# A change to a kernel

A Trainium2 kernel in Tile for eight cores. Each change is traced through the code before it is run; then its result is given, and at the end why.

## The inputs

From the reference program:

~~~python
D_MODEL = 2048
BATCH = 1
SEQ = 256
DEPTH = 1
PLE_DIM = 256
R_HEADS = 16
R_HEAD = 64
R_WIDTH = R_HEADS * R_HEAD
DECAY_LORA = 64
AAA_LORA = 64
GATE_LORA = 160
R_GN_EPS = 64e-5
RWKV_COLS = 3 * R_WIDTH + DECAY_LORA + AAA_LORA + GATE_LORA
M_HEADS = 8
M_QK = 64
M_V = 128
M_WIDTH = M_HEADS * M_V
CONV_K = 4
CHUNK = 128
M_NORM_EPS = 1e-6
MLSTM_COLS = 2 * M_HEADS * M_QK + 2 * M_WIDTH + 2 * M_HEADS
GATE_COLS = 2 * D_MODEL
IN_COLS = RWKV_COLS + MLSTM_COLS + GATE_COLS
N_GROUPS = 4
EXPERTS_PER_GROUP = 8
N_EXPERTS = N_GROUPS * EXPERTS_PER_GROUP
TOP_K = 2
D_EXPERT = 512
MOE_BLOCK = 128
LN_EPS = 1e-5
ALPHA = (2 * DEPTH) ** 0.25
BETA = (8 * DEPTH) ** -0.25
kernel_name = 'hybrid_rwkv7_mlstm_hmoe_block'
F32 = jnp.float32
~~~

The reference program's inputs, by name, type and shape, before any split over the cores:

~~~text
x: bfloat16 [1, 256, 2048]
p: bfloat16 [1, 1, 256, 256]
w_in: bfloat16 [1, 2048, 10544]
mu_shift: bfloat16 [1, 3360]
w0: bfloat16 [1, 1024]
w_w2: bfloat16 [1, 64, 1024]
a0: bfloat16 [1, 1024]
w_a2: bfloat16 [1, 64, 1024]
w_g2: bfloat16 [1, 160, 1024]
k_k: bfloat16 [1, 1024]
k_a: bfloat16 [1, 1024]
r_k: bfloat16 [1, 16, 64]
lnx_w: bfloat16 [1, 1024]
lnx_b: bfloat16 [1, 1024]
conv_w: bfloat16 [1, 4, 1024]
conv_b: bfloat16 [1, 1024]
i_bias: bfloat16 [1, 8]
f_bias: bfloat16 [1, 8]
mh_w: bfloat16 [1, 1024]
b_gate: bfloat16 [1, 4096]
w_br: bfloat16 [1, 1024, 2048]
w_bm: bfloat16 [1, 1024, 2048]
w_out: bfloat16 [1, 2048, 2048]
ln1_w: bfloat16 [1, 2048]
ln1_b: bfloat16 [1, 2048]
w_rg: bfloat16 [1, 2048, 4]
b_rg: bfloat16 [1, 4]
w_re: bfloat16 [1, 2048, 32]
b_re: bfloat16 [1, 32]
w_gate: bfloat16 [1, 32, 2048, 512]
w_up: bfloat16 [1, 32, 2048, 512]
w_down: bfloat16 [1, 32, 512, 2048]
w_pg: bfloat16 [1, 2048, 2048]
w_ple: bfloat16 [1, 256, 2048]
ln2_w: bfloat16 [1, 2048]
ln2_b: bfloat16 [1, 2048]
~~~

## The kernel

This version passes the check below. Parts that the changes do not touch are left out, as marked.

~~~python
import math
import contextlib
import concourse.bass as bass
import concourse.tile as tile
from concourse import mybir
F32 = mybir.dt.float32
BF = mybir.dt.bfloat16
U8 = mybir.dt.uint8
I32 = mybir.dt.int32
ACT = mybir.ActivationFunctionType
ALU = mybir.AluOpType
AX = ("core_a", "core_b", "hbm")
RG = [list(range(8))]
ALPHA = 2.0 ** 0.25
CDEC = 0.5 * math.exp(-0.5)
CAP = 64
NR = 17
def input_shard_spec():
    return {
        "w_w2": (None, None, AX), "w_a2": (None, None, AX), "w_g2": (None, None, AX),
        "w0": (None, AX), "a0": (None, AX), "k_k": (None, AX), "k_a": (None, AX),
        "lnx_w": (None, AX), "lnx_b": (None, AX), "r_k": (None, AX, None),
        "i_bias": (None, AX), "f_bias": (None, AX), "mh_w": (None, AX),
        "w_br": (None, None, AX), "w_bm": (None, None, AX), "w_out": (None, None, AX),
        "w_pg": (None, None, AX), "w_ple": (None, None, AX),
        "w_gate": (None, AX, None, None), "w_up": (None, AX, None, None),
        "w_down": (None, AX, None, None),
    }
def kernel(tc, ins, outs):
    nc = tc.nc
    V, S, G, PE, SY = nc.vector, nc.scalar, nc.gpsimd, nc.tensor, nc.sync
    ds = bass.ds
    pid = SY.partition_id()
    pid_g = G.partition_id()
    pid_v = V.partition_id()
    es = contextlib.ExitStack()
    with es:
        P = es.enter_context(tc.sbuf_pool(name="pers", bufs=1))
        RW = es.enter_context(tc.sbuf_pool(name="ring", bufs=11))
        PS = es.enter_context(tc.psum_pool(name="ps", bufs=4))
        QS = es.enter_context(tc.psum_pool(name="qs", bufs=2))
        GS = es.enter_context(tc.psum_pool(name="gs", bufs=2))
        esA = contextlib.ExitStack()
        W = esA.enter_context(tc.sbuf_pool(name="stage1", bufs=1))
        W2 = esA.enter_context(tc.sbuf_pool(name="stage1r", bufs=2))
        _n = [0]
        def ps(shape, dt=F32, pool=None):
            _n[0] += 1
            if pool is not None:
                return pool.tile(shape, dt, tag="q", name=f"ps{_n[0]}")
            return PS.tile(shape, dt, tag="ps", name=f"ps{_n[0]}")
        def sb(shape, dt, name, pool=P, tag=None):
            if tag:
                return pool.tile(shape, dt, name=name, tag=tag)
            return pool.tile(shape, dt, name=name)
        moe_ring = [None, 0]
        def ring(n=4096):
            _n[0] += 1
            if moe_ring[0] is not None:
                c = moe_ring[1]
                moe_ring[1] += 1
                if c in (10, 11, 22, 23):
                    return moe_ring[0].tile([128, n], BF, tag="w2", name=f"rw{_n[0]}")
            return RW.tile([128, n], BF, tag="w", name=f"rw{_n[0]}")
        def tt(out, a, b, op, eng=V):
            return eng.tensor_tensor(out=out, in0=a, in1=b, op=op)
        def ts(out, a, s1, s2, o0, o1=None, eng=V):
            if o1 is None:
                return eng.tensor_scalar(out=out, in0=a, scalar1=s1, scalar2=None, op0=o0)
            return eng.tensor_scalar(out=out, in0=a, scalar1=s1, scalar2=s2, op0=o0, op1=o1)
        def stt(out, a, s, b, o0, o1):
            return V.scalar_tensor_tensor(out=out, in0=a, scalar=s, in1=b, op0=o0, op1=o1)
        def act(out, in_, func, bias=None, scale=None):
            kw = {}
            if bias is not None:
                kw["bias"] = bias
            if scale is not None:
                kw["scale"] = scale
            return S.activation(out=out, in_=in_, func=func, **kw)
        def mm(out, lhsT, rhs, start, stop):
            PE.matmul(out, lhsT, rhs, start=start, stop=stop)
        nhalf = sb([128, 4], F32, "nhalf")
        V.memset(nhalf[:], -0.5)
        def rsqrt(name, out, x, n, eps, op=ALU.add, pool=None):
            xe = sb([128, n], F32, name + "xe", pool or W)
            ts(xe[:], x, eps, None, op)
            return tt(out, xe[:], nhalf[:, 0:n], ALU.pow, G)
# ... lines 88 to 90 left out
        idn = sb([128, 128], BF, "idn")
# ... lines 92 to 102 left out
        S.dma_start(out=prow[3:5, :], in_=ins["mu_shift"][0, 3072:3328].rearrange("(a b) -> a b", a=2))
        S.dma_start(out=prow[0:3, :], in_=ins["mu_shift"][0, 0:3072].rearrange("(a b) -> a b", a=3)[:, ds(S.partition_id() * 128, 128)])
        S.dma_start(out=wwa[0:64, :], in_=ins["w_w2"][0])
        S.dma_start(out=wwa[64:128, :], in_=ins["w_a2"][0])
# ... lines 107 to 124 left out
        def rowb(name, src, n):
            t = sb([128, n], BF, name)
            G.dma_start(out=t[:], in_=src.partition_broadcast(128))
            return t
# ... lines 129 to 131 left out
        def wcols(dst, col, n, q=4):
            for j in range(0, 16, q):
                SY.dma_start(out=dst[:, j:j + q, :], in_=w_in[0, j * 128:(j + q) * 128, ds(col, n)].rearrange("(j p) c -> p j c", p=128))
        LW = 288
# ... lines 136 to 196 left out
        V.tensor_copy(out=iot2[:], in_=io_t[:])
        V.tensor_copy(out=ios[:], in_=io_s[:])
        idf = sb([128, 128], F32, "idf")
        V.tensor_copy(out=idf[:], in_=idn[:])
# ... lines 201 to 211 left out
        V.tensor_copy(out=xr[:], in_=xr_i[:])
# ... lines 213 to 218 left out
        V.tensor_copy(out=cmask[:, 1, :], in_=gtm[:])
# ... lines 220 to 229 left out
        V.tensor_copy(out=MM0[:].rearrange("p c h t -> p (c h) t"), in_=idn[:].unsqueeze(1).to_broadcast([128, 4, 128]))
        V.tensor_copy(out=MT0[:].rearrange("p c h t -> p (c h) t"), in_=idn[:].unsqueeze(1).to_broadcast([128, 4, 128]))
        ET = sb([128, 2, 3, 2, 128], BF, "ET", W)
        T3 = sb([128, 2, 3, 2, 128], BF, "T3", W)
        KR = sb([128, 2, 2, 2, 128], BF, "KR", W)
# ... lines 235 to 237 left out
        def busy(n, after):
            p = ps([128, 512], pool=QS)
            with tc.issue_after(after.ins):
                for _ in range(n):
                    mm(p[:], idn[:], wpl[:].rearrange("p a b -> p (a b)"), True, True)
        def proj(w, c0, n, pool=None, after=None):
            if after is not None:
                with tc.issue_after(after.ins):
                    return proj(w, c0, n, pool)
            p = ps([n, 256], pool=pool)
            for j in range(16):
                wj = w[j // 8][:, j % 8, c0:c0 + n] if isinstance(w, list) else w[:, j, c0:c0 + n]
                last_mm[0] = PE.matmul(p[:], wj, xT[:, j, :], start=j == 0, stop=j == 15)
            return p
        def shift(name, p, mu, om_, n, odt=F32):
            rot = name in ("wa", "g1", "g2")
            zp = sb([n, 257], F32, name + "zp", W2, tag="zp")
            V.memset(zp[:, 0:1], 0.0)
            act(zp[:, 1:257], p, ACT.Copy, scale=mu)
            z = sb([n, 256], odt, name + "z", W2 if rot else W, tag="zt" if rot else None)
            stt(z[:], p, om_, zp[:, 0:256], ALU.mult, ALU.add)
            return z
        def shifti(name, p, i, odt=F32):
            return shift(name, p[:], cols[:, i:i + 1], omu[:, i:i + 1], 128, odt)
# ... lines 262 to 266 left out
        V.tensor_copy(out=cols[:], in_=pcol[:])
# ... lines 268 to 285 left out
        V.tensor_copy(out=wain[64:128, :], in_=zwa[64:128, :])
# ... lines 287 to 289 left out
            xc = sb([128, 2, 256], F32, "xc", tag="xc")
# ... lines 291 to 303 left out
        V.tensor_copy(out=rnx[:], in_=rnt[:].unsqueeze(2).to_broadcast([128, 4, 64]))
        Q = sb([128, 257], F32, "Q", W)
        V.memset(Q[:, 0:1], 0.0)
        V.tensor_tensor_scan(out=Q[:, 1:257], data0=th[:], data1=ones[:], initial=0.0, op0=ALU.add, op1=ALU.add)
# ... lines 308 to 328 left out
        def c2(a):
            return a.rearrange("p (c t) -> p c t", c=2)
        LT = [sb([128, 2, 128], BF, f"LT{c}", W) for c in range(2)]
# ... lines 332 to 348 left out
        MM = [MM0[:, c] for c in range(2)]
        MT = [MT0[:, c] for c in range(2)]
# ... lines 351 to 419 left out
        S.copy(out=vT[:], in_=p[:])
        BK = sb([128, 2, 128], BF, "BK", W)
# ... lines 422 to 424 left out
        S.copy(out=BK[:], in_=p[:])
# ... lines 426 to 445 left out
        V.tensor_copy(out=bon[:], in_=p[:])
# ... lines 447 to 451 left out
        for c in range(2):
# ... lines 453 to 463 left out
            U = sb([128, 2, 64], BF, f"U{c}", W)
# ... lines 465 to 501 left out
        lf = ea
        stt(lf[:], zf[:], 0.0, ea[:], ALU.min, ALU.subtract)
        Fc = sb([1, 256], F32, "Fc", W)
        V.tensor_tensor_scan(out=Fc[:], data0=ones[0:1, :], data1=lf[:], initial=0.0, op0=ALU.mult, op1=ALU.add)
        rows = sb([1, 3, 256], F32, "rows", W)
        tt(rows[:, 0, :], irow[:], Fc[:], ALU.subtract)
        V.tensor_tensor_scan(out=rows[:, 1, :], data0=ones[0:1, :], data1=rows[:, 0, :], initial=-3.0e38, op0=ALU.mult, op1=ALU.max)
        tt(rows[:, 2, :], Fc[:], rows[:, 1, :], ALU.add)
        pqk = proj(wqk, 0, 128, GS)
        zc = sb([128, 259], F32, "zc", W, tag="t_t2")
        V.memset(zc[:, 0:3], 0.0)
# ... lines 513 to 519 left out
        ct = sb([128, 256], F32, "ct", W, tag="t_rnx")
        act(ct[:], ca[:], ACT.Tanh, scale=0.5)
        stt(ct[:], ct[:], 1.0, ca[:], ALU.add, ALU.mult)
        mq = sb([64, 256], BF, "mq", W)
        mk_ = sb([64, 256], BF, "mk_", W)
        act(mq[:], ct[0:64, :], ACT.Copy, scale=0.5)
        act(mk_[:], ct[64:128, :], ACT.Copy, scale=0.0625)
        pg = ps([128, 2, 128], pool=QS)
        for t in range(2):
            mm(pg[:, t, :], sg1[:, t * 128:(t + 1) * 128], wgg[:, 0, :], True, False)
            mm(pg[:, t, :], sg2[:, t * 128:(t + 1) * 128], wgg[0:32, 1, :], False, True)
        lwg = sb([128, 2, 128], F32, "lwg", W)
        bvg = sb([128, 2, 128], F32, "bvg", W)
        tt(lwg[:], pg[:], lnxw[:].unsqueeze(1).to_broadcast([128, 2, 128]), ALU.mult)
        tt(bvg[:], pg[:], bvf, ALU.mult)
        yTr = [sb([128, 128], BF, f"yTr{t}") for t in range(2)]
        for t in range(2):
# ... lines 537 to 547 left out
            for h in range(2):
                stt(yn[:, h, :], yp[:, h, :], mv[:, h, 0:1], lw_h[:, h, :], ALU.subtract, ALU.mult)
            yb = sb([128, 2, 64], BF, f"yb{t}", W)
            for h in range(2):
                stt(yb[:, h, :], yn[:, h, :], rs[:, h:h + 1], bv_h[:, h, :], ALU.mult, ALU.add)
            p = ps([128, 128], BF)
            PE.transpose(p[:], yb[:].rearrange("p a b -> p (a b)"), idn[:])
            S.copy(out=yTr[t][:], in_=p[:])
        yall = sb([128, 4096], BF, "yall", tag="B")
        yma = yall[:, 0:2048].rearrange("p (r t) -> p r t", r=8)
# ... lines 558 to 562 left out
        def bcast(i, every, mine, **kw):
            n = cc.remote_dma_broadcast_einops(every, mine, remote_sem=cc.sems[i], **kw)
            sent = nc.cur_bb.bb.instructions[-1]
            cc.wait_inc(cc.sems[i], n, acquire=[every])
            return sent
# ... lines 568 to 574 left out
        for t in range(2):
            p = ps([128, 256], pool=GS)
            for j in range(16):
                last_vo = PE.matmul(p[:], xT[:, j, t * 128:(t + 1) * 128], wvo[:, j, :, :].rearrange("p a b -> p (a b)"), start=j == 0, stop=j == 15)
            act(om[:, t, :], p[:, 128:256], ACT.Tanh, scale=0.5)
            V.tensor_copy(out=Vm[:, t, 0:128], in_=p[:, 0:128])
        for t in range(2):
            stt(om[:, t, :], om[:, t, :], 1.0, mhh[:], ALU.add, ALU.mult)
        pM = ps([128, 256], pool=QS)
        pc = ps([128, 2, 2], pool=QS)
# ... lines 585 to 590 left out
        V.tensor_copy(out=gcol[:, 0, :], in_=pc[:, 0, :])
        act(gcol[:, 1, :], pc[:, 1, :], ACT.Exp, scale=-1.0)
        ts(gcol[:, 1, :], gcol[:, 1, :], 1e18, None, ALU.min)
        exs = []
        for s_, t0_, n in ((0, 0, 256), (1, 128, 128)):
            ex = sb([128, n], F32, f"ex{s_}", W, tag="t_av" if s_ == 0 else "t_io3")
            act(ex[:], pM[:, t0_:t0_ + n], ACT.Exp, bias=gcol[:, 0, s_:s_ + 1], scale=-1.0)
            G.affine_select(out=ex[:, 0:128], in_=ex[:, 0:128], pattern=[[1, 128]], compare_op=ALU.is_ge, fill=0.0, base=0, channel_multiplier=-1)
            exs.append(ex)
        ST = sb([128, 3, 128], BF, "ST", W)
# ... lines 601 to 614 left out
        for t in range(2):
            st = sb([128, 6], F32, f"mst{t}", W)
            V.bn_stats(out=st[:], in_=pn_[:, t, 0:128])
            V.bn_aggr(out=mv[:, t, :], in_=st[:])
        stt(den[:, 0, :], den[:, 1, :], 1e-6, mv[:, :, 1], ALU.mult, ALU.add)
        with tc.issue_after(sent_y):
            rsqrt("rm", den[:, 1, :], den[:, 0, :], 2, 1e-37, ALU.max)
        hm = sb([128, 2, 128], F32, "hm", W)
        yb = sb([128, 2, 128], BF, "ymb", W)
        for t in range(2):
            stt(hm[:, t, :], pn_[:, t, 0:128], mv[:, t, 0:1], om[:, t, :], ALU.subtract, ALU.mult)
        for t in range(2):
            ts(yb[:, t, :], hm[:, t, :], den[:, 1, t:t + 1], None, ALU.mult)
        p = ps([128, 2, 128], BF, pool=QS)
        for t in range(2):
            ym_t = PE.transpose(p[:, t, :], yb[:, t, :], idn[:])
        S.copy(out=yTm[:], in_=p[:].rearrange("p a b -> p (a b)"))
        gt = sb([128, 2, 2, 256], F32, "gt", tag="gt")
        for q in (1, 0):
            for j in range(2):
                p = proj(wg[q], 128 * j, 128, GS, None if q else ym_t)
                act(gt[:, q, j, :], p[:], ACT.Tanh, bias=hb[:, 2 * q + j:2 * q + j + 1], scale=0.5)
        sent_ym = bcast(0, yma, yTm[:], repeat="R p t -> S p R t")
        esA.close()
        moe_ring[0] = es.enter_context(tc.sbuf_pool(name="ring2", bufs=2, reuse_waits="tile"))
        W = es.enter_context(tc.sbuf_pool(name="stage2", bufs=1, reuse_waits="tile"))
# ... lines 641 to 643 left out
        for t in range(2):
            p = ps([128, 2, 128])
            for j in range(2):
                for c in range(8):
                    with tc.issue_after(ym_t.ins):
                        mm(p[:, j, :], wb[:, 0, c, 128 * j:128 * j + 128], yra[t][:, c, :], c == 0, c == 7)
            stt(u1[:, t], gt[:, 0, :, t * 128:(t + 1) * 128], 1.0, p[:], ALU.add, ALU.mult)
        for t in range(2):
            p = ps([128, 2, 128])
            for j in range(2):
                for c in range(8):
                    last_mix = PE.matmul(p[:, j, :], wb[:, 1, c, 128 * j:128 * j + 128], yma[:, c, t * 128:(t + 1) * 128], start=c == 0, stop=c == 7)
            stt(u2[:, t], gt[:, 1, :, t * 128:(t + 1) * 128], 1.0, p[:], ALU.add, ALU.mult)
            last_mt = tt(mixT[t][:], u1[:, t], u2[:, t], ALU.add)
            bcast(3 + t, mal[:, t], mixT[t][:], repeat="R p a t -> S p R a t")
        x1m = [sb([128, 134], F32, f"x1m{t}", W) for t in range(2)]
        for t in range(2):
# ... lines 661 to 664 left out
            xq = x1m[t][:, 0:128].bitcast(BF)
            stt(xq, p[:], 0.5, xc[:, t, :], ALU.mult, ALU.add)
            V.bn_stats(out=x1m[t][:, 128:134], in_=xq)
            bcast(5 + t, x1a[:, t], x1m[t][:], repeat="R p f -> S p R f")
# ... lines 669 to 678 left out
        for d, s in ((wrs, wrt), (brs, brt)):
            for o, n, c in ((0, 4, 0), (4, 8, og * 8 + 4), (12, 4, pid_g * 4 + 4), (16, 1, og)):
                G.tensor_copy(out=d[..., o:o + n], in_=s[..., ds(c, n)])
        p = ps([128, 32], BF, pool=QS)
        PE.transpose(p[:], lrow[:], idn[0:32, 0:32])
        l1 = sb([128, 2, 16], F32, "l1")
        V.tensor_copy(out=l1[:].rearrange("p a b -> p (a b)"), in_=p[:])
        l1b = sb([128, 16, 2], BF, "l1b")
        V.tensor_copy(out=l1b[:].rearrange("p j a -> p a j"), in_=p[:].rearrange("p (a j) -> p a j", a=2))
        onb = sb([128, 128], BF, "onb")
        V.memset(onb[:], 1.0)
        wrb = sb([128, 16, NR], BF, "wrb", W)
        tt(wrb[:], wrs[:], l1[:, 1, :].unsqueeze(2).to_broadcast([128, 16, NR]), ALU.mult)
        tt(wrs[:], wrs[:], l1[:, 0, :].unsqueeze(2).to_broadcast([128, 16, NR]), ALU.mult)
        prc = ps([128, 2, NR], pool=QS)
        for q, w_ in ((0, wrb), (1, wrs)):
# ... lines 695 to 708 left out
        with tc.issue_after(last_mt.ins):
            for j in range(16):
                ts(wpg[:, j, :], wpg[:, j, :], l1[:, 0, j:j + 1], None, ALU.mult)
        ppT = sb([128, 2, 256], BF, "ppT", W, tag="y20")
        p = ps([128, 2, 2, 128], BF, pool=QS)
        for j in range(2):
            for t in range(2):
                with tc.issue_after(last_mix.ins):
                    PE.transpose(p[:, j, t, :], pp[:, t, 128 * j:128 * j + 128], idn[:])
        act(ppT[:].rearrange("p a b -> p (a b)"), p[:].rearrange("p a t b -> p (a t b)"), ACT.Copy, scale=0.5)
        busy(4, last_mix)
        pls2 = sb([128, 2, 256], BF, "pls2", W)
        p = ps([128, 2, 256], pool=QS)
        for a in range(2):
            for j in range(2):
                with tc.issue_after(last_wo.ins):
                    last_pl = PE.matmul(p[:, a, :], wpl[:, j, a * 128:(a + 1) * 128], ppT[:, j, :], start=j == 0, stop=j == 1)
        S.copy(out=pls2[:], in_=p[:])
        busy(5, last_pl)
        xh = sb([128, 2, 2048], BF, "xh", W, tag="xh")
        x1T = sb([128, 16, 256], BF, "x1T", W, tag="x1T")
        OH = sb([128, 2, 4, CAP], BF, "OH", W)
        OHw = sb([128, 2, 4, CAP], BF, "OHw", W)
        OHT = sb([128, 2, 256], BF, "OHT", W)
        own = sb([128, 2, 4], F32, "own", W)
        mo = sb([128, 2, 4], BF, "mo", W)
        mv = sb([128, 2, 2], F32, "l1mv", W)
# ... lines 736 to 740 left out
        rk = sb([128, 2, 4], F32, "rk", W)
        pple = [ps([128, 256], pool=GS) for _ in range(2)]
        def ple(t, a):
            for j in range(16):
                mm(pple[a][:, t * 128:(t + 1) * 128], wpg[:, j, a * 128:(a + 1) * 128], x1T[:, j, t * 128:(t + 1) * 128], j == 0, j == 15)
        prt = ps([128, 2, NR], pool=QS)
        prk = ps([128, 2, 4], pool=QS)
        for t in range(2):
# ... lines 749 to 752 left out
            for q in range(4):
                p = ps([128, 4, 128], BF)
                for j in range(4):
                    PE.transpose(p[:, j, :], x1a[:, t, 2 * q + j // 2, (j % 2) * 64:(j % 2) * 64 + 64].bitcast(BF), idn[:])
                last_cp = (V.tensor_copy if q % 2 else S.copy)(out=x1T[:, 4 * q:4 * q + 4, t * 128:(t + 1) * 128], in_=p[:])
            for j in range(16):
                last_rt = PE.matmul(prt[:, t, :], x1T[:, j, t * 128:(t + 1) * 128], wrs[:, j, :], start=j == 0, stop=j == 15)
            with tc.issue_after(last_rt.ins):
                ple(0, t)
            with tc.issue_after(last_cp.ins):
                ts(xh[:, t, :].rearrange("p (a b) -> p a b", a=8), x1a[:, t, :, 0:128].bitcast(BF), mv[:, t, 0:1], l1r[:, t:t + 1], ALU.subtract, ALU.mult)
            stt(lg[:, t, :], rcc[:, 1, :], mv[:, t, 0:1], prt[:, t, :], ALU.mult, ALU.add)
            stt(lg[:, t, :], lg[:, t, :], l1r[:, t:t + 1], rcc[:, 0, :], ALU.mult, ALU.add)
            V.tensor_reduce(out=gm[:, t:t + 1], in_=lg[:, t, 0:4], axis=mybir.AxisListType.X, op=ALU.max)
            V.max(out=t8[:, t, :], in_=lg[:, t, 4:12])
            tt(gsel[:, t:t + 1], lg[:, t, 16:17], gm[:, t:t + 1], ALU.is_ge)
            last_mo = stt(mo[:, t, :], lg[:, t, 12:16], t8[:, t, 1:2], gsel[:, t:t + 1].to_broadcast([128, 4]), ALU.is_ge, ALU.mult)
            ts(rk[:, t], mo[:, t], -4096.0, 4096.0, ALU.mult, ALU.add)
        for t in range(2):
# ... lines 772 to 775 left out
        for t in range(2):
            with tc.issue_after(last_mo.ins):
                tt(rk[:, t], rk[:, t], prk[:, t], ALU.add)
                tt(OH[:, t], iot2[:, 0:CAP].unsqueeze(1).to_broadcast([128, 4, CAP]), rk[:, t].unsqueeze(2).to_broadcast([128, 4, CAP]), ALU.is_equal)
        with tc.issue_after(prk_mm.ins):
            ple(1, 0)
        lw1 = sb([128, 2, 2, 256], BF, "lw1", W)
        lw2 = sb([128, 2, 2, 256], BF, "lw2", W)
        with tc.issue_after(pow_l.ins):
            for dst, names in ((lw1, ("ln1_w", "ln1_b")), (lw2, ("ln2_w", "ln2_b"))):
                for q, nm in enumerate(names):
                    for g in range(4):
                        G.dma_start(out=dst[32 * g:32 * g + 32, q], in_=ins[nm][0, :].rearrange("(d g c) -> g d c", d=2, g=4)[g].partition_broadcast(32))
        XsT = sb([128, 16, 4 * CAP], BF, "XsT", tag="C")
        for j2 in range(8):
            p = ps([128, 2, 4 * CAP])
            for a in range(2):
                j = 2 * j2 + a
                for t in range(2):
                    last_g = PE.matmul(p[:, a, :], xh[:, t, j * 128:(j + 1) * 128], OH[:, t].rearrange("p a b -> p (a b)"), start=t == 0, stop=t == 1)
            for a in range(2):
                j = 2 * j2 + a
                if j2 % 2:
                    last_xs = ts(XsT[:, j, :], p[:, a, :], l1[:, 0, j:j + 1], l1[:, 1, j:j + 1], ALU.mult, ALU.add)
                else:
                    act(XsT[:, j, :], p[:, a, :], ACT.Identity, bias=l1[:, 1, j:j + 1], scale=l1[:, 0, j:j + 1])
        with tc.issue_after(last_g.ins):
            ple(1, 1)
        sgs = [sb([128, 256], F32, f"sg{a}", W, tag=f"sg{a}") for a in range(2)]
        for a in range(2):
            S.copy(out=sgs[a][:], in_=pple[a][:])
        late = contextlib.ExitStack()
        late.enter_context(tc.issue_after(last_xs.ins))
        pcn = ps([1, 4], pool=QS)
        for t in range(2):
            mm(pcn[:], onb[:, 0:1], mo[:, t, :], t == 0, t == 1)
        cnt = sb([1, 12], F32, "cnt", W)
        flg = sb([1, 1], I32, "flg", W)
        stt(cnt[:, 0:4], pcn[:], CAP + 0.5, bits[:], ALU.is_gt, ALU.mult)
        ts(cnt[:, 4:8], pcn[:], 128.5, 16.0, ALU.is_gt, ALU.mult)
        tt(cnt[:, 0:4], cnt[:, 0:4], cnt[:, 4:8], ALU.add)
        V.tensor_reduce(out=cnt[:, 8:9], in_=cnt[:, 0:4], axis=mybir.AxisListType.X, op=ALU.add)
        V.tensor_copy(out=flg[:], in_=cnt[:, 8:9])
        c4 = sb([128, 2, 8], F32, "c4", W)
        ge = sb([128, 2, 4], F32, "ge", W)
        tt(ge[:], lg[:, :, 0:4], gm[:].unsqueeze(2).to_broadcast([128, 2, 4]), ALU.subtract)
        act(ge[:], ge[:], ACT.Exp)
        el = sb([128, 2, 5], F32, "el", W)
        tt(el[:, :, 0:4], lg[:, :, 12:16], t8[:, :, 0:1].to_broadcast([128, 2, 4]), ALU.subtract)
        tt(el[:, :, 4:5], t8[:, :, 1:2], t8[:, :, 0:1], ALU.subtract)
        act(el[:], el[:], ACT.Exp)
        V.tensor_reduce(out=c4[:, :, 0:1], in_=ge[:], axis=mybir.AxisListType.X, op=ALU.add)
        stt(c4[:, :, 1:2], el[:, :, 4:5], 1.0, c4[:, :, 0:1], ALU.add, ALU.mult)
        ts(c4[:, :, 1:2], c4[:, :, 1:2], 2.0, None, ALU.mult)
        V.reciprocal(out=c4[:, :, 2:3], in_=c4[:, :, 1:2])
        tt(own[:], el[:, :, 0:4], c4[:, :, 2:3].to_broadcast([128, 2, 4]), ALU.mult)
        for t in range(2):
            tt(OHw[:, t], OH[:, t], own[:, t, :].unsqueeze(2).to_broadcast([128, 4, CAP]), ALU.mult)
        late.close()
        def onehots():
            for pr in range(2):
                p = ps([128, 2, 128], BF, pool=QS)
                for t in range(2):
                    PE.transpose(p[:, t, :], OHw[:, t, 2 * pr:2 * pr + 2, :].rearrange("p a b -> p (a b)"), idn[:])
                S.copy(out=OHT[:, pr, :], in_=p[:].rearrange("p a b -> p (a b)"))
        ET_ = mybir.EngineType
        CE = (ET_.PE, ET_.Activation, ET_.DVE)
        def onehot(dst, e, s0, n):
            for t in range(2):
                tt(dst[:, t, :], iot2[:, s0:s0 + n], rk[:, t, e:e + 1].to_broadcast([128, n]), ALU.is_equal)
        H2 = sb([128, 4, 4, 64], BF, "H2o", W)
        ho = sb([128, 2, 256], BF, "ho", W)
        OH2T = sb([128, 4, 256], BF, "OH2T", W)
        povf = sb([128, 2, 8, 256], BF, "povf", W)
        with tc.issue_after(sent_ym):
            G.memset(povf[:].rearrange("p a b c -> p (a b c)"), 0.0)
        def swish(h_, gate, up, w):
            th_ = sb([128, 512], F32, "tho", W, tag="xo")
            act(th_[:, 0:w], gate, ACT.Tanh, scale=0.5)
            stt(th_[:, 0:w], th_[:, 0:w], 1.0, gate, ALU.add, ALU.mult)
            tt(h_, th_[:, 0:w], up, ALU.mult)
        def flip(dst, h_, n):
            p = ps([128, 4, n], BF, pool=QS)
            for f in range(4):
                PE.transpose(p[:, f, :], h_[:, f * 128:(f + 1) * 128], idn[0:n, 0:n])
            S.copy(out=dst, in_=p[:])
        def weighted(oh, e, dst, n):
            for t in range(2):
                tt(oh[:, t, :], oh[:, t, :], own[:, t, e:e + 1].to_broadcast([128, n]), ALU.mult)
            p = ps([128, 256], pool=GS)
            for r0 in range(0, 128, n):
                for t in range(2):
                    mm(p[r0:r0 + n, t * 128:(t + 1) * 128], oh[:, t, :], idn[:], True, True)
            V.tensor_copy(out=dst, in_=p[:])
        def over(e, wts):
            xo = sb([128, 16, 64], BF, f"xo{e}", W, tag="xo")
            for h in range(2):
                p = ps([128, 8, 64], pool=QS)
                for jj in range(8):
                    j = 8 * h + jj
                    for t in range(2):
                        mm(p[:, jj, :], xh[:, t, j * 128:(j + 1) * 128], oh4[:, t, e, :], t == 0, t == 1)
                if h:
                    for jj in range(8):
                        j = 8 + jj
                        act(xo[:, j, :], p[:, jj, :], ACT.Identity, bias=l1[:, 1, j:j + 1], scale=l1[:, 0, j:j + 1])
                else:
                    tt(xo[:, 0:8, :], p[:], l1[:, 0, 0:8].unsqueeze(2).to_broadcast([128, 8, 64]), ALU.mult)
                    tt(xo[:, 0:8, :], xo[:, 0:8, :], l1[:, 1, 0:8].unsqueeze(2).to_broadcast([128, 8, 64]), ALU.add)
            pg = [ps([128, 256], pool=GS) for _ in range(2)]
            for q in range(2):
                for j in range(16):
                    for h in range(2):
                        mm(pg[q][64 * h:64 * h + 64, :], xo[:, j, :], wts[q][j // 8][:, j % 8, 256 * h:256 * h + 256], j == 0, j == 15)
            swish(ho[:, e % 2, :], pg[0][:], pg[1][:], 256)
        def over_down(e, dh, wd):
            if dh == 0:
                p = ps([128, 2, 2, 64], BF, pool=QS)
                for b in range(2):
                    PE.transpose(p[:, b].rearrange("p a s -> p (a s)"), ho[:, e % 2, b * 128:(b + 1) * 128], idn[:])
                S.copy(out=H2[:, e].rearrange("p (a b) s -> p a b s", a=2), in_=p[:].rearrange("p b a s -> p a b s"))
            y2 = sb([128, 512], BF, f"y2{e}{dh}", W, tag=f"y2{dh}")
            py = ps([128, 512], pool=QS)
            for f in range(4):
                for n in range(2):
                    mm(py[64 * n:64 * n + 64, :], H2[:, e, f, :], wd[:, f, n * 512:(n + 1) * 512], f == 0, f == 3)
            V.tensor_copy(out=y2[:, 0:256], in_=py[:, 0:256])
            S.copy(out=y2[:, 256:512], in_=py[:, 256:512])
            for i2 in (0, 2, 1, 3):
                hs = slice(64 * (i2 // 2), 64 * (i2 // 2) + 64)
                p = ps([128, 2, 256], pool=GS if i2 % 2 else QS)
                o = povf[:, dh, 2 * i2:2 * i2 + 2, :]
                for a in range(2):
                    i = 2 * (i2 % 2) + a
                    if i2 % 2:
                        mm(p[:, a, :], idn[:], o[:, a, :], True, False)
                    mm(p[:, a, :], y2[hs, i * 128:(i + 1) * 128], OH2T[hs, e, :], i2 % 2 == 0, True)
                if i2 % 2:
                    S.copy(out=o, in_=p[:])
                else:
                    tt(o, p[:], o, ALU.add)
        pall = sb([128, 2, 8, 8, 32], BF, "pall", tag="A")
        fin = sb([128, 8, 2, 256], BF, "fin", tag="B")
        plea = sb([128, 8, 2, 32], BF, "plea")
        blk2 = contextlib.ExitStack()
        cc = blk2.enter_context(tc.collective(replica_groups=RG, sems=5, shared_outs=[pall[:], fin[:], plea[:]]))
        H = [sb([128, 4, CAP], BF, f"H{e}", W) for e in range(4)]
        oh4 = sb([128, 2, 4, 64], BF, "oh4", W)
        for t in range(2):
            with tc.issue_after(last_xs.ins):
                tt(oh4[:, t], iot2[:, 64:128].unsqueeze(1).to_broadcast([128, 4, 64]), rk[:, t].unsqueeze(2).to_broadcast([128, 4, 64]), ALU.is_equal)
        def over_onehots():
            ohw4 = sb([128, 2, 4, 64], BF, "ohw4", W, tag="own2")
            for t in range(2):
                tt(ohw4[:, t], oh4[:, t], own[:, t, :].unsqueeze(2).to_broadcast([128, 4, 64]), ALU.mult)
            for e in range(4):
                p = ps([128, 256], pool=GS)
                for r0 in (0, 64):
                    for t in range(2):
                        with tc.issue_after(last_gu[0].ins):
                            mm(p[r0:r0 + 64, t * 128:(t + 1) * 128], ohw4[:, t, e, :], idn[:], True, True)
                S.copy(out=OH2T[:, e, :], in_=p[:])
        def load_gu(e, nm):
            res = []
            for h in range(2):
                r_ = ring()[:].rearrange("p (j c) -> p j c", c=512)
                for j in range(8):
                    SY.dma_start(out=r_[:, j, :], in_=ins[nm][0, e, (8 * h + j) * 128:(8 * h + j + 1) * 128, :])
                res.append(r_)
            return res
        def swiglu(dst, pg, name, n):
            th_ = sb([128, 4, n], F32, name, W, tag=name)
            act(th_[:], pg[:, 0], ACT.Tanh, scale=0.5)
            stt(th_[:], th_[:], 1.0, pg[:, 0], ALU.add, ALU.mult)
            return tt(dst, th_[:], pg[:, 1], ALU.mult)
        last_gu = [None]
        last_sw = [last_xs]
        regs = []
        def gate_up(e):
            wts = [load_gu(e, "w_gate"), load_gu(e, "w_up")]
            def run(dst, x, name):
                pg = ps([128, 2, 4, CAP])
                with tc.issue_after(last_sw[0].ins):
                    for q in range(2):
                        for f in range(4):
                            for j in range(16):
                                last_gu[0] = PE.matmul(pg[:, q, f, :], wts[q][j // 8][:, j % 8, f * 128:(f + 1) * 128], x(j), start=j == 0, stop=j == 15)
                last_sw[0] = swiglu(dst, pg, name, CAP)
            run(H[e][:], lambda j: XsT[:, j, e * CAP:(e + 1) * CAP], "sth")
            if e == 0:
                with tc.issue_after(last_gu[0].ins):
                    regs.append(nc.values_load(flg[0:1, 0:1], engines=CE, min_val=0, max_val=79))
            with tc.issue_after(last_sw[0].ins), tc.If((regs[0] & (1 << e)) > 0):
                over(e, wts)
            if e == 0:
                with tc.issue_after(last_gu[0].ins):
                    regs.append(nc.values_load(flg[0:1, 0:1], engines=CE + (ET_.Pool,), min_val=0, max_val=79))
        Y = sb([128, 2, 2048], BF, "Y", W, tag="x1T")
        def load_down(e, dh):
            r_ = ring()[:].rearrange("p (f c) -> p f c", c=1024)
            for n in range(2):
                for f in range(4):
                    SY.dma_start(out=r_[:, f, n * 512:(n + 1) * 512], in_=ins["w_down"][0, e, f * 128:(f + 1) * 128, dh * 1024 + n * 512:dh * 1024 + (n + 1) * 512])
            return r_
        def loads(pr, dh):
            return [load_down(2 * pr + i, dh) for i in range(2)]
        def down(pr, dh, wd):
            for n in range(2):
                py = ps([128, 512])
                for f in range(4):
                    for i in range(2):
                        mm(py[64 * i:64 * i + 64, :], H[2 * pr + i][:, f, :], wd[i][:, f, n * 512:(n + 1) * 512], f == 0, f == 3)
                (V.tensor_copy if n else S.copy)(out=Y[:, pr, dh * 1024 + n * 512:dh * 1024 + (n + 1) * 512], in_=py[:])
        def down_over(pr, dhs, wds):
            with tc.If((regs[0] & (3 << 2 * pr)) > 0):
                for i in range(2):
                    with tc.If((regs[0] & (1 << 2 * pr + i)) > 0):
                        for dh in dhs:
                            over_down(2 * pr + i, dh, wds[dh][i])
        def rest():
            n = 128
            xo = [sb([128, 8, n], BF, f"xo3{h}", W, tag=f"u{h + 1}") for h in range(2)]
            w3 = sb([128, 4, 512], BF, "w3", tag="gt")[:]
            for e in range(4):
                oh = sb([128, 2, n], BF, f"oh3{e}", W, tag="mixT0")
                onehot(oh, e, 128, n)
                for j0 in range(0, 16, 4):
                    p = ps([128, 4, n], pool=QS)
                    for jj in range(4):
                        j = j0 + jj
                        for t in range(2):
                            mm(p[:, jj, :], xh[:, t, j * 128:(j + 1) * 128], oh[:, t, :], t == 0, t == 1)
                    for jj in range(4):
                        j = j0 + jj
                        act(xo[j // 8][:, j % 8, :], p[:, jj, :], ACT.Identity, bias=l1[:, 1, j:j + 1], scale=l1[:, 0, j:j + 1])
                pg = [ps([128, 512], pool=QS) for _ in range(2)]
                for q, nm in enumerate(("w_gate", "w_up")):
                    for j0 in range(0, 16, 4):
                        G.dma_start(out=w3, in_=ins[nm][0, e, j0 * 128:(j0 + 4) * 128, :].rearrange("(j p) c -> p j c", p=128))
                        for j in range(4):
                            mm(pg[q][:], xo[(j0 + j) // 8][:, (j0 + j) % 8, :], w3[:, j, :], j0 + j == 0, j0 + j == 15)
                h_ = sb([128, 512], BF, f"h3{e}", W, tag="y20")
                swish(h_[:], pg[0][:], pg[1][:], 512)
                H3 = sb([128, 4, n], BF, f"H3{e}", W, tag="y21")
                flip(H3[:], h_, n)
                OH3T = sb([128, 256], BF, f"OH3T{e}", W, tag="mixT1")
                weighted(oh, e, OH3T[:], n)
                for dh in range(2):
                    for q in range(2):
                        G.dma_start(out=w3, in_=ins["w_down"][0, e, :, dh * 1024 + q * 512:dh * 1024 + (q + 1) * 512].rearrange("(f p) c -> p f c", p=128))
                        py = ps([128, 512], pool=QS)
                        for f in range(4):
                            mm(py[:], H3[:, f, :], w3[:, f, :], f == 0, f == 3)
                        y3 = sb([128, 512], BF, f"y3{e}{dh}{q}", W, tag="oh3y")
                        S.copy(out=y3[:], in_=py[:])
                        for i2 in range(2):
                            p = ps([128, 2, 256], pool=QS)
                            for a in range(2):
                                i = 2 * i2 + a
                                mm(p[:, a, :], y3[:, i * 128:(i + 1) * 128], OH3T[:], True, True)
                            o = povf[:, dh, 4 * q + 2 * i2:4 * q + 2 * i2 + 2, :]
                            tt(o, p[:], o, ALU.add)
        gate_up(0)
        gate_up(1)
        with tc.issue_after(last_sw[0].ins):
            onehots()
            over_onehots()
        plem = sb([128, 8, 2, 32], BF, "plem", W)
        mrx = sb([128, 2, 2, 128], F32, "mrx", W, tag="u1")
        mrb = sb([128, 2, 256], F32, "mrb", W, tag="u2")
        p = ps([128, 2, 256], pool=QS)
        for t in range(2):
            with tc.issue_after(last_xs.ins):
                V.tensor_copy(out=mrx[:, 0, t, :], in_=mv[:, t, 0:1].to_broadcast([128, 128]))
                V.tensor_copy(out=mrx[:, 1, t, :], in_=l1r[:, t:t + 1].to_broadcast([128, 128]))
        for q in range(2):
            for t in range(2):
                mm(p[:, q, t * 128:(t + 1) * 128], mrx[:, q, t, :], idf[:], True, True)
        S.copy(out=mrb[:], in_=p[:])
        for a in range(2):
            sg = sgs[a]
            stt(sg[:], mrb[:, 0, :], pgb[:, a, 0:1], sg[:], ALU.mult, ALU.add)
            tt(sg[:], sg[:], mrb[:, 1, :], ALU.mult)
            act(sg[:], sg[:], ACT.Tanh, bias=pgb[:, a, 1:2], scale=0.5)
            stt(plem[:, :, a, :], sg[:].rearrange("p (s t) -> p s t", s=8), 1.0, pls2[:, a].rearrange("p (s t) -> p s t", s=8), ALU.add, ALU.mult)
        bcast(0, plea[:], plem[:], rearrange="R p S a t -> S p R a t")
        own2 = sb([128, 2, 256], BF, "own2", W, tag="own2")
        with tc.issue_after(last_xs.ins):
            V.memset(own2[:], 0.0)
        for t in range(2):
            V.tensor_copy(out=own2[:, t, t * 128:(t + 1) * 128], in_=idn[:])
        sel = sb([128, 2, 32], BF, "sel", W)
        V.tensor_copy(out=sel[:], in_=own2[:, :, ds(pid_v * 32, 32)])
        base = sb([128, 512], F32, "base", tag="xc")
        p = ps([128, 512], pool=QS)
        for dh in range(2):
            for g in range(4):
                c = (dh * 4 + g) * 256
                for t in range(2):
                    mm(p[32 * g:32 * g + 32, dh * 256:dh * 256 + 256], sel[:, t, :], xh[:, t, c:c + 256], t == 0, t == 1)
        stt(base[:], p[:], ALPHA, lw1[:, 0].rearrange("p a b -> p (a b)"), ALU.mult, ALU.mult)
        stt(base[:], lw1[:, 1].rearrange("p a b -> p (a b)"), ALPHA, base[:], ALU.mult, ALU.add)
        wd = [loads(0, dh) for dh in range(2)]
        for dh in range(2):
            down(0, dh, wd[dh])
        down_over(0, (0, 1), wd)
        gate_up(2)
        with tc.If(regs[1] > 15):
            rest()
        gate_up(3)
        part = sb([128, 2, 8, 8, 32], BF, "part", W, tag="xh")
        pT = [ps([128, 256], pool=QS) for _ in range(2)]
        acc = sb([128, 512], F32, "acc", W)
        st2 = sb([128, 2, 6], F32, "st2", W)
        wd = [loads(1, dh) for dh in range(2)]
        for dh in range(2):
            down(1, dh, wd[dh])
            down_over(1, (dh,), wd)
            for i2 in range(4):
                pc_ = ps([128, 2, 256])
                for a in range(2):
                    i = 8 * dh + 2 * i2 + a
                    mm(pc_[:, a, :], idn[:], povf[:, dh, 2 * i2 + a, :], True, False)
                    for pr in range(2):
                        last_c = PE.matmul(pc_[:, a, :], Y[:, pr, i * 128:(i + 1) * 128], OHT[:, pr, :], start=False, stop=pr == 1)
                o = part[:, dh, :, 2 * i2:2 * i2 + 2, :]
                (V.tensor_copy if i2 % 2 else S.copy)(out=o, in_=pc_[:].rearrange("p a (s t) -> p s a t", s=8))
            bcast(1 + dh, pall[:, dh], part[:, dh], rearrange="R p S a t -> S p R a t")
        for dh in range(2):
            for a in range(2):
                for r in range(9):
                    with tc.issue_after(last_c.ins):
                        for g in range(4):
                            i = 2 * g + a
                            if r == 0:
                                src = plea[:, 4 * dh + g, a, :]
                            else:
                                src = pall[:, dh, r - 1, i, :]
                            mm(pT[dh][32 * g:32 * g + 32, a * 128:a * 128 + 128], src, idn[:], r == 0, r == 8)
            sl = slice(dh * 256, dh * 256 + 256)
            tt(acc[:, sl], pT[dh][:], base[:, sl], ALU.add)
            V.bn_stats(out=st2[:, dh, :], in_=acc[:, sl])
        mg = sb([128, 4], F32, "mg", W)
        V.bn_aggr(out=mg[:, 0:2], in_=st2[:].rearrange("p a b -> p (a b)"))
        stt(mg[:, 1:2], mg[:, 0:1], mg[:, 0:1], mg[:, 1:2], ALU.mult, ALU.add)
        grp = sb([128, 4, 32], F32, "grp")
        for g in range(4):
            for q in range(4):
                V.tensor_scalar(out=grp[32 * g:32 * g + 32, q, :], in0=idf[32 * g:32 * g + 32, 32 * g:32 * g + 32], scalar1=0.25, scalar2=None, op0=ALU.mult)
        p = ps([128, 2], pool=QS)
        mm(p[:], grp[:].rearrange("p a b -> p (a b)"), mg[:, 0:2], True, True)
        ms = sb([128, 4], F32, "ms", W)
        V.tensor_copy(out=ms[:, 0:2], in_=p[:])
        stt(ms[:, 2:3], ms[:, 0:1], ms[:, 0:1], ms[:, 1:2], ALU.mult, ALU.subtract)
        ts(ms[:, 2:3], ms[:, 2:3], -1.0, 0.0, ALU.mult, ALU.max)
        rsqrt("l2r", ms[:, 3:4], ms[:, 2:3], 1, 1e-5, pool=W)
        o1 = sb([128, 512], BF, "o1", W, tag="sg0")
        o2 = sb([128, 2, 256], BF, "o2", W, tag="sg1")
        for dh in range(2):
            sl = slice(dh * 256, dh * 256 + 256)
            stt(o1[:, sl], acc[:, sl], ms[:, 0:1], lw2[:, 0, dh, :], ALU.subtract, ALU.mult)
        for dh in range(2):
            sl = slice(dh * 256, dh * 256 + 256)
            stt(o2[:, dh, :], o1[:, sl], ms[:, 3:4], lw2[:, 1, dh, :], ALU.mult, ALU.add)
            bcast(3 + dh, fin[:, :, dh, :], o2[:, dh, :], repeat="R p f -> S p R f")
            for g in range(4):
# ... lines 1142 to 1154 left out
~~~

## The check

Each version is built for the chip and then run in the instruction-level simulator with its race detector on. The run must end, and the outputs must be finite and agree with the reference within bounds. A version can fail by a data race, a semaphore race, a deadlock, NaN or inf, wrong values, a read of memory that it has not written, or a refusal by the build. The simulator fills memory that was never written with NaN and refuses most reads of bytes that still belong to an earlier tile. Tile gives a tile its slot at its first write; tiles of one tag take their slots in the order in which the code first writes them, while other ready work may be reordered; a deadlock over slots is found when the kernel is built.

## Change 1, to the kernel above

~~~diff
--- before.py
+++ after.py
@@ -844,16 +844,16 @@
             for t in range(2):
                 tt(dst[:, t, :], iot2[:, s0:s0 + n], rk[:, t, e:e + 1].to_broadcast([128, n]), ALU.is_equal)
         H2 = sb([128, 4, 4, 64], BF, "H2o", W)
-        ho = sb([128, 2, 256], BF, "ho", W)
-        OH2T = sb([128, 4, 256], BF, "OH2T", W)
+        ho = sb([64, 2, 512], BF, "ho", W)
+        OH2T = {}
         povf = sb([128, 2, 8, 256], BF, "povf", W)
         with tc.issue_after(sent_ym):
             G.memset(povf[:].rearrange("p a b c -> p (a b c)"), 0.0)
-        def swish(h_, gate, up, w):
-            th_ = sb([128, 512], F32, "tho", W, tag="xo")
-            act(th_[:, 0:w], gate, ACT.Tanh, scale=0.5)
-            stt(th_[:, 0:w], th_[:, 0:w], 1.0, gate, ALU.add, ALU.mult)
-            tt(h_, th_[:, 0:w], up, ALU.mult)
+        def swish(h_, gate, up, n):
+            th_ = sb([128, 512], F32, "tho", W, tag="xo")[0:n, :]
+            act(th_, gate, ACT.Tanh, scale=0.5)
+            stt(th_, th_, 1.0, gate, ALU.add, ALU.mult)
+            tt(h_, th_, up, ALU.mult)
         def flip(dst, h_, n):
             p = ps([128, 4, n], BF, pool=QS)
             for f in range(4):
@@ -880,20 +880,20 @@
                         j = 8 + jj
                         act(xo[:, j, :], p[:, jj, :], ACT.Identity, bias=l1[:, 1, j:j + 1], scale=l1[:, 0, j:j + 1])
                 else:
-                    tt(xo[:, 0:8, :], p[:], l1[:, 0, 0:8].unsqueeze(2).to_broadcast([128, 8, 64]), ALU.mult)
-                    tt(xo[:, 0:8, :], xo[:, 0:8, :], l1[:, 1, 0:8].unsqueeze(2).to_broadcast([128, 8, 64]), ALU.add)
-            pg = [ps([128, 256], pool=GS) for _ in range(2)]
-            for q in range(2):
-                for j in range(16):
-                    for h in range(2):
-                        mm(pg[q][64 * h:64 * h + 64, :], xo[:, j, :], wts[q][j // 8][:, j % 8, 256 * h:256 * h + 256], j == 0, j == 15)
-            swish(ho[:, e % 2, :], pg[0][:], pg[1][:], 256)
+                    for j in (0, 4):
+                        o = xo[:, j:j + 4, :]
+                        tt(o, p[:, j:j + 4], l1[:, 0, j:j + 4].unsqueeze(2).to_broadcast([128, 4, 64]), ALU.mult)
+                        tt(o, o, l1[:, 1, j:j + 4].unsqueeze(2).to_broadcast([128, 4, 64]), ALU.add)
+            pg = ps([128, 512], pool=QS)
+            for j in range(16):
+                for q in range(2):
+                    mm(pg[64 * q:64 * q + 64, :], xo[:, j, :], wts[q][j // 8][:, j % 8, :], j == 0, j == 15)
+            swish(ho[:, e % 2, :], pg[0:64, :], pg[64:128, :], 64)
         def over_down(e, dh, wd):
             if dh == 0:
-                p = ps([128, 2, 2, 64], BF, pool=QS)
-                for b in range(2):
-                    PE.transpose(p[:, b].rearrange("p a s -> p (a s)"), ho[:, e % 2, b * 128:(b + 1) * 128], idn[:])
-                S.copy(out=H2[:, e].rearrange("p (a b) s -> p a b s", a=2), in_=p[:].rearrange("p b a s -> p a b s"))
+                flip(H2[:, e], ho[:, e % 2, :], 64)
+                OH2T[e] = sb([128, 256], BF, f"OH2T{e}", W, tag="OH2T")
+                weighted(oh4[:, :, e, :], e, OH2T[e][:], 64)
             y2 = sb([128, 512], BF, f"y2{e}{dh}", W, tag=f"y2{dh}")
             py = ps([128, 512], pool=QS)
             for f in range(4):
@@ -909,7 +909,7 @@
                     i = 2 * (i2 % 2) + a
                     if i2 % 2:
                         mm(p[:, a, :], idn[:], o[:, a, :], True, False)
-                    mm(p[:, a, :], y2[hs, i * 128:(i + 1) * 128], OH2T[hs, e, :], i2 % 2 == 0, True)
+                    mm(p[:, a, :], y2[hs, i * 128:(i + 1) * 128], OH2T[e][hs, :], i2 % 2 == 0, True)
                 if i2 % 2:
                     S.copy(out=o, in_=p[:])
                 else:
@@ -924,17 +924,6 @@
         for t in range(2):
             with tc.issue_after(last_xs.ins):
                 tt(oh4[:, t], iot2[:, 64:128].unsqueeze(1).to_broadcast([128, 4, 64]), rk[:, t].unsqueeze(2).to_broadcast([128, 4, 64]), ALU.is_equal)
-        def over_onehots():
-            ohw4 = sb([128, 2, 4, 64], BF, "ohw4", W, tag="own2")
-            for t in range(2):
-                tt(ohw4[:, t], oh4[:, t], own[:, t, :].unsqueeze(2).to_broadcast([128, 4, 64]), ALU.mult)
-            for e in range(4):
-                p = ps([128, 256], pool=GS)
-                for r0 in (0, 64):
-                    for t in range(2):
-                        with tc.issue_after(last_gu[0].ins):
-                            mm(p[r0:r0 + 64, t * 128:(t + 1) * 128], ohw4[:, t, e, :], idn[:], True, True)
-                S.copy(out=OH2T[:, e, :], in_=p[:])
         def load_gu(e, nm):
             res = []
             for h in range(2):
@@ -1015,7 +1004,7 @@
                         for j in range(4):
                             mm(pg[q][:], xo[(j0 + j) // 8][:, (j0 + j) % 8, :], w3[:, j, :], j0 + j == 0, j0 + j == 15)
                 h_ = sb([128, 512], BF, f"h3{e}", W, tag="y20")
-                swish(h_[:], pg[0][:], pg[1][:], 512)
+                swish(h_[:], pg[0][:], pg[1][:], n)
                 H3 = sb([128, 4, n], BF, f"H3{e}", W, tag="y21")
                 flip(H3[:], h_, n)
                 OH3T = sb([128, 256], BF, f"OH3T{e}", W, tag="mixT1")
@@ -1039,7 +1028,11 @@
         gate_up(1)
         with tc.issue_after(last_sw[0].ins):
             onehots()
-            over_onehots()
+        wd = [loads(0, dh) for dh in range(2)]
+        for dh in range(2):
+            down(0, dh, wd[dh])
+        down_over(0, (0, 1), wd)
+        gate_up(2)
         plem = sb([128, 8, 2, 32], BF, "plem", W)
         mrx = sb([128, 2, 2, 128], F32, "mrx", W, tag="u1")
         mrb = sb([128, 2, 256], F32, "mrb", W, tag="u2")
@@ -1059,27 +1052,6 @@
             act(sg[:], sg[:], ACT.Tanh, bias=pgb[:, a, 1:2], scale=0.5)
             stt(plem[:, :, a, :], sg[:].rearrange("p (s t) -> p s t", s=8), 1.0, pls2[:, a].rearrange("p (s t) -> p s t", s=8), ALU.add, ALU.mult)
         bcast(0, plea[:], plem[:], rearrange="R p S a t -> S p R a t")
-        own2 = sb([128, 2, 256], BF, "own2", W, tag="own2")
-        with tc.issue_after(last_xs.ins):
-            V.memset(own2[:], 0.0)
-        for t in range(2):
-            V.tensor_copy(out=own2[:, t, t * 128:(t + 1) * 128], in_=idn[:])
-        sel = sb([128, 2, 32], BF, "sel", W)
-        V.tensor_copy(out=sel[:], in_=own2[:, :, ds(pid_v * 32, 32)])
-        base = sb([128, 512], F32, "base", tag="xc")
-        p = ps([128, 512], pool=QS)
-        for dh in range(2):
-            for g in range(4):
-                c = (dh * 4 + g) * 256
-                for t in range(2):
-                    mm(p[32 * g:32 * g + 32, dh * 256:dh * 256 + 256], sel[:, t, :], xh[:, t, c:c + 256], t == 0, t == 1)
-        stt(base[:], p[:], ALPHA, lw1[:, 0].rearrange("p a b -> p (a b)"), ALU.mult, ALU.mult)
-        stt(base[:], lw1[:, 1].rearrange("p a b -> p (a b)"), ALPHA, base[:], ALU.mult, ALU.add)
-        wd = [loads(0, dh) for dh in range(2)]
-        for dh in range(2):
-            down(0, dh, wd[dh])
-        down_over(0, (0, 1), wd)
-        gate_up(2)
         with tc.If(regs[1] > 15):
             rest()
         gate_up(3)
@@ -1101,6 +1073,23 @@
                 o = part[:, dh, :, 2 * i2:2 * i2 + 2, :]
                 (V.tensor_copy if i2 % 2 else S.copy)(out=o, in_=pc_[:].rearrange("p a (s t) -> p s a t", s=8))
             bcast(1 + dh, pall[:, dh], part[:, dh], rearrange="R p S a t -> S p R a t")
+        own2 = sb([128, 2, 256], BF, "own2", W)
+        with tc.issue_after(last_xs.ins):
+            V.memset(own2[:], 0.0)
+        for t in range(2):
+            V.tensor_copy(out=own2[:, t, t * 128:(t + 1) * 128], in_=idn[:])
+        sel = sb([128, 2, 32], BF, "sel", W)
+        V.tensor_copy(out=sel[:], in_=own2[:, :, ds(pid_v * 32, 32)])
+        base = sb([128, 512], F32, "base", tag="xc")
+        p = ps([128, 512], pool=QS)
+        for dh in range(2):
+            for g in range(4):
+                c = (dh * 4 + g) * 256
+                for t in range(2):
+                    with tc.issue_after(last_c.ins):
+                        mm(p[32 * g:32 * g + 32, dh * 256:dh * 256 + 256], sel[:, t, :], xh[:, t, c:c + 256], t == 0, t == 1)
+        stt(base[:], p[:], ALPHA, lw1[:, 0].rearrange("p a b -> p (a b)"), ALU.mult, ALU.mult)
+        stt(base[:], lw1[:, 1].rearrange("p a b -> p (a b)"), ALPHA, base[:], ALU.mult, ALU.add)
         for dh in range(2):
             for a in range(2):
                 for r in range(9):
~~~

### Trace

1. The hunks in order.
 - `ho` goes from `[128, 2, 256]` to `[64, 2, 512]`. `OH2T` turns from one tile into a dict. `swish` now takes a partition count.
 - `over`: the bias step runs in two groups of four. One QS tile `pg` of 512 columns holds gate on partitions 0-63 and up on 64-127.
 - `over_down`: `flip` fills `H2`. A tile `OH2T{e}`, tag `"OH2T"`, is made when `dh == 0`, and `weighted` scales `oh4` in place.
 - The `mm` into `p[:, a, :]` reads `OH2T[e][hs, :]`.
 - `over_onehots` goes, with `ohw4` (tag `own2`).
 - `rest` passes `n` to `swish`.
 - Down projection of pair 0 and `gate_up(2)` move before the `plem` block.
 - `own2`, `sel` and `base` move behind the loop that writes `part`. Their matmuls get `issue_after(last_c.ins)`, and `own2` loses its tag argument.

2. `swish` from `over`: `pg[0:64, :]` and `pg[64:128, :]` are PSUM. `tt(h_, th_, up)` reads `th_` in SBUF at partition 0 and `up` in PSUM at partition 64. Is the mismatch illegal? The Trainium skill ties the refusal and the hang to two SBUF inputs in different quadrants, and limits a VectorE instruction to one tensor input from PSUM. Here there is one input of each, so the operands are legal.

3. `pg` in `over`: j=0, q=0 starts on partitions 0-63, then q=1 starts on 64-127. Does the second start clear the first group's bits? The skill states that the zero region is bank × written quadrants. Quadrants 0-1 and 2-3 are disjoint, so j=1 through j=15 accumulate in each half. The shapes agree: `xo[:, j, :]` is 64 columns, giving 64 output rows, and 512 fp32 fill one bank.

4. `flip(H2[:, e], ho[:, e % 2, :], 64)`: four transposes of 64×128 write `[128, 4, 64]`, the shape of `H2[:, e]`. The identity slice is `idn[0:64, 0:64]`. `ho` is written in `over(e)` under the bit-e condition, and `over_down(e)` is under the same bit. `ho[:, 0]` for e=0 is consumed by `down_over(0, ...)` before `gate_up(2)` reuses it. This closes.

5. `weighted(oh4[:, :, e, :], ...)` multiplies `oh4` in place. Is it applied twice, or before `over` reads the unweighted mask? It is called only for `dh == 0`, once per e, and `over(e)` sits in `gate_up(e)`, before either `down_over`. Slices of other e are untouched. For n=64 the loop has r0=0 and 64, giving copies on both halves that `hs` needs. Values hold.

6. `OH2T{e}`, tag `"OH2T"`, pool `W` with `bufs=1`: one slot for four tiles. Pair 0 calls `down_over(0, (0, 1), wd)`. With i=0, e=0, dh=0 writes `OH2T0` and dh=1 reads it; then e=1 writes `OH2T1` and reads it. Each life ends before the next begins.
 Pair 1 calls `down_over(1, (dh,), wd)` inside `for dh in range(2)`. At dh=0: e=2 writes `OH2T2`, then e=3 writes `OH2T3`. At dh=1: e=2 reads `OH2T[2][hs, :]`, and e=3 reads `OH2T[3]`. So does `OH2T2` live past the first write of `OH2T3`? Yes. The first write of `OH2T3` needs the only slot, whose release depends on every accessor of `OH2T2`. One accessor is in the dh=1 conditional, which stands after the conditional holding the write. A conditional is scheduled as one unit, so its write cannot be put behind the later block; moreover the dh=1 block reads `OH2T3` itself. The slot wait is circular, whatever the runtime flag.

7. `xh` and `part`: `part = sb([128, 2, 8, 8, 32], BF, "part", W, tag="xh")` shares the single slot of `xh`, 8192 bytes each. Old last readers of `xh` were `over(3)`, `rest` and the `base` matmuls, all ahead of the first copy into `part`. Now `mm(p[32 * g:...], sel[:, t, :], xh[:, t, c:c + 256], ...)` stands after that copy and is held by `issue_after(last_c.ins)`.
 By hand: dh=0, i2=0 fills `pc_` slot 0 and copies it into `part`; i2=1 to 3 take the other three of `PS` `bufs=4`. dh=1 needs slots again for `down` and four more `pc_`, and `last_c` finally names the matmul of dh=1, i2=3, a=1, pr=1. That matmul needs `pc_` slots freed by copies into `part`. The copies need the slot of `xh`. Its release needs the `base` matmuls. Those wait for `last_c`. Is there an escape? Four PSUM slots cannot hold eight `pc_` tiles plus the `down` tiles, so none: the ring closes.

8. Moved names: `sel`, `own2` and `base` are all written before their reads. `base` keeps tag `xc` and gets a first write after `xc`'s readers. `p` of QS is first written ahead of `pT`, whose matmuls stand later. Removed `ohw4` leaves no reader; `own2` without a tag takes its own name, the same 1024 bytes. Space: `ho` +1024, `OH2T` −1536, so it does not grow.

9. The `plem` block moved behind `gate_up(2)`: `mrx` and `mrb` (tags `u1`, `u2`) still precede `rest`'s `xo3` tiles in code order, and `bcast(0, ...)` keeps its own `sems[0]`. `plea` is read in the final loop, later. Nothing is found there.

10. Weighing: two slot cycles, the `xh`/`part` ring and the `OH2T2`/`OH2T3` reuse, are certain on every schedule because they depend on code order and `bufs` only. Both would be met when slots are assigned, during the build, before any value is computed. The arithmetic and operands elsewhere look sound. The forecast is a deadlock over tile slots.

Verdict before the run: it deadlocks (chance of passing: 3 in 100).

### Result

The version deadlocked.

~~~text
concourse.bass_interp.DeadlockException: Deadlock detected!
Tile OH2T3_3941 (needed by I-3928, BassTileConditionalBlock from kernel.py::981) is waiting for a slot of tag 'OH2T' of pool 'stage2' (bufs=1); all of that tag's slots are held by OH2T2_3887.
If the tiles on a line above must be live at the same time, raise bufs= for their tag or give some of them another tag.
Core 0 deadlocked waiting for tile slot OH2T3_3941 (space=SB, bytes=65536, tag=Some("OH2T_stage2_1145")) in instruction I-3928
~~~

## Trying a fix

Step 6 found it: `OH2T3` waits for the slot of tag `OH2T` (bufs=1) that `OH2T2` holds. Two alternating tags supply it. Step 7's `xh`/`part` ring is mended too: `part` takes tag `C`, whose `XsT`, also 8192 bytes, is last read in `gate_up(3)`.

~~~diff
--- before.py
+++ after.py
@@ -893,5 +893,5 @@
             if dh == 0:
                 flip(H2[:, e], ho[:, e % 2, :], 64)
-                OH2T[e] = sb([128, 256], BF, f"OH2T{e}", W, tag="OH2T")
+                OH2T[e] = sb([128, 256], BF, f"OH2T{e}", W, tag=f"OH2T{e % 2}")
                 weighted(oh4[:, :, e, :], e, OH2T[e][:], 64)
             y2 = sb([128, 512], BF, f"y2{e}{dh}", W, tag=f"y2{dh}")
@@ -1056,5 +1056,5 @@
             rest()
         gate_up(3)
-        part = sb([128, 2, 8, 8, 32], BF, "part", W, tag="xh")
+        part = sb([128, 2, 8, 8, 32], BF, "part", tag="C")
         pT = [ps([128, 256], pool=QS) for _ in range(2)]
         acc = sb([128, 512], F32, "acc", W)
~~~

Each pair then has two slots, and `OH2T0` and `OH2T1` end before pair 1. `part` waits only for `XsT`, so the late `base` matmuls may hold `xh`. Space in stage2 stays level with the passing kernel: `ho` adds 1024 bytes, two `OH2T` slots save 1024, and tag `C` does not grow. Risks are the gate and up operands on different PSUM partitions and a left-out user of `C`; both look small. Chance of passing: 85 in 100.

The patched version passed the check.

The run confirms both edits together, but neither alone, so the `xh` ring is not proven by a run; the patched version was not run on a chip. The patch cures the slot faults and writes no new `issue_after`. The first copy into `part` now waits for the last read of `XsT` instead of the last read of `xh`. It keeps the late `base` block and its `issue_after(last_c.ins)`. It gives up 512 of the 1536 bytes that the change had saved on `OH2T`.

## Why change 1 failed

Tiles that are alive together need as many slots as there are of them, and a conditional is scheduled as one unit, so a wait inside it cannot be met by a later block. The first half comes from the message, the second from how conditional blocks are scheduled.

Before the change one `OH2T` tile held all four experts, and no slot changed hands. The `base` matmuls stood ahead of `part`. The second rule is that the last reader of a tile must not wait, through any chain, for work that needs its slot.

On a chip. The build stops while the instructions are being ordered, so no program exists and nothing reaches a chip.

The trace in hindsight. Step 6 decided the result, and its reasoning on the two conditionals holds. The build stopped on `OH2T`, so no message ever showed step 7's ring. It follows from the printed lines, and the patched version no longer has it, since `part` does not take the slot of `xh`.

Recounted, per partition: `ho` grows from 1024 to 2048 bytes. `OH2T` shrinks from 2048 to 512 in the change and takes 1024 in the patched version. `xh`, `part` and `XsT` are 8192 each.

One clause of step 5 is false as written: `over(e)` does not stand before either `down_over` for every e, since `gate_up(2)` and `gate_up(3)` come after `down_over(0, (0, 1), wd)`. Its conclusion holds, because that call scales only the slices of `oh4` for e=0 and e=1, and each `over(e)` precedes the `down_over` of its own pair.

One clause of step 10 is false too: the `xh`/`part` ring does not depend on code order and `bufs` only. As step 7 traced it, the ring also needs the edge of `issue_after(last_c.ins)`, which holds the `base` matmuls back.

To carry over. When one shared tile becomes one tile per expert on a `bufs=1` tag, trace every caller's loop order: a caller that visits all experts in one pass and returns to them in the next keeps their tiles alive together.
